# A change to a kernel

A Trainium2 kernel in raw Bass. Each change is traced through the code before it is run; then its result is given, and at the end why.

## The inputs

From the reference program:

~~~python
D_MODEL = 1024
BATCH = 1
SEQ = 1024
DEPTH = 1
DEC_BATCH = 8
DEC_SEQ = 16
PAST_LEN = 512
CHUNK = 64
Q_BLOCK = 128
EPS = 1e-6
D_FF = 2816
MLA_HEADS = 8
Q_LORA = 384
KV_LORA = 256
NOPE_DIM = 64
ROPE_DIM = 32
MLA_V_DIM = 64
ROPE_THETA = 10000.0
FOX_HEADS = 8
FOX_HEAD_DIM = 64
FOX_W = FOX_HEADS * FOX_HEAD_DIM
MIX_W = MLA_HEADS * MLA_V_DIM + FOX_W
IN_COLS = Q_LORA + KV_LORA + ROPE_DIM + 3 * FOX_W + FOX_HEADS
kernel_name = "mla_fox_macaron_streaming_step"
_drawn_inputs = setup_inputs
def setup_inputs(seed: int = 0) -> dict:
    key = jax.random.key(seed)
    ks = jax.random.split(key, 32)
    f32 = jnp.float32
    def nrm(k, shape, scale=1.0):
        return jax.random.normal(k, shape, f32) * scale
    def gain(k, n):
        return 1.0 + 0.02 * jax.random.normal(k, (DEPTH, n), f32)
    return {
        "x_prompt": nrm(ks[0], (BATCH, SEQ, D_MODEL)),
        "x_sample": nrm(ks[1], (DEC_BATCH, DEC_SEQ, D_MODEL)),
        "cache_mla_ckv": nrm(ks[2], (DEPTH, DEC_BATCH, PAST_LEN, KV_LORA)),
        "cache_mla_krope": nrm(ks[3], (DEPTH, DEC_BATCH, PAST_LEN, ROPE_DIM)),
        "cache_fox_k": nrm(ks[4], (DEPTH, DEC_BATCH, PAST_LEN, FOX_HEADS, FOX_HEAD_DIM)),
        "cache_fox_v": nrm(ks[5], (DEPTH, DEC_BATCH, PAST_LEN, FOX_HEADS, FOX_HEAD_DIM)),
        "cache_fox_logf": jax.nn.log_sigmoid(3.0 + nrm(ks[6], (DEPTH, DEC_BATCH, PAST_LEN, FOX_HEADS))),
        "g_ffn1_pre": gain(ks[7], D_MODEL),
        "g_ffn1_post": gain(ks[8], D_MODEL),
        "w_ffn1_gu": nrm(ks[9], (DEPTH, D_MODEL, 2 * D_FF), D_MODEL ** -0.5),
        "w_ffn1_down": nrm(ks[10], (DEPTH, D_FF, D_MODEL), D_FF ** -0.5),
        "g_mix_pre": gain(ks[11], D_MODEL),
        "g_mix_post": gain(ks[12], D_MODEL),
        "w_in": nrm(ks[13], (DEPTH, D_MODEL, IN_COLS), D_MODEL ** -0.5),
        "b_forget": 3.0 + 0.1 * nrm(ks[14], (DEPTH, FOX_HEADS)),
        "g_q_latent": gain(ks[15], Q_LORA),
        "w_q_up": nrm(ks[16], (DEPTH, Q_LORA, MLA_HEADS * (NOPE_DIM + ROPE_DIM)), Q_LORA ** -0.5),
        "g_kv_latent": gain(ks[17], KV_LORA),
        "w_kv_up": nrm(ks[18], (DEPTH, KV_LORA, MLA_HEADS * (NOPE_DIM + MLA_V_DIM)), KV_LORA ** -0.5),
        "w_out": nrm(ks[19], (DEPTH, MIX_W, D_MODEL), MIX_W ** -0.5),
        "g_ffn2_pre": gain(ks[20], D_MODEL),
        "g_ffn2_post": gain(ks[21], D_MODEL),
        "w_ffn2_gu": nrm(ks[22], (DEPTH, D_MODEL, 2 * D_FF), D_MODEL ** -0.5),
        "w_ffn2_down": nrm(ks[23], (DEPTH, D_FF, D_MODEL), D_FF ** -0.5),
    }
def setup_inputs(seed=0):
    import zlib
    import numpy as np
    out = dict(_drawn_inputs(seed))
    spreads = {}
    factors = {'g_ffn1_pre': 3.283,
     'g_ffn1_post': 4.945,
     'g_mix_post': 11.92,
     'g_q_latent': 8.0,
     'g_kv_latent': 3.02,
     'g_ffn2_pre': 21.505,
     'g_ffn2_post': 34.792,
     'cache_fox_logf': 4.089}
    for name, (base, spread) in spreads.items():
        noise = np.random.default_rng([zlib.crc32(name.encode()), seed]).standard_normal(out[name].shape)
        drawn = base * np.exp(spread * noise) if base else spread * noise
        out[name] = __import__('jax').numpy.asarray(drawn.astype(out[name].dtype))
    for name, factor in factors.items():
        out[name] = (out[name] * factor).astype(out[name].dtype)
    return out
~~~

## The kernel

This version passes the check below. Parts that the changes do not touch are left out, as marked.

~~~python
import numpy as np
import concourse.bass as bass
from concourse import mybir
from contextlib import ExitStack
F32, F32R, BF16 = mybir.dt.float32, mybir.dt.float32r, mybir.dt.bfloat16
ACT, ALU, AX = mybir.ActivationFunctionType, mybir.AluOpType, mybir.AxisListType
P = 128
D = 1024
KD = D // P
SEQ, DECB, DECT, PAST = 1024, 8, 16, 512
T = SEQ + DECB * DECT
TT = T // P
PT = SEQ // P
# ... lines 14 to 19 left out
HALF = 512
# ... lines 21 to 33 left out
    def sb(self, name, shape, dt=F32):
        return self.ctx.enter_context(self.nc.sbuf_tensor(f"{self.tag}_{name}", shape, dt))
    def ps(self, name, shape, dt=F32):
        return self.ctx.enter_context(self.nc.psum_tensor(f"{self.tag}_{name}", shape, dt))
    def sem(self, name):
        self.sems.append(self.ctx.enter_context(self.nc.semaphore(f"{self.tag}_{name}")))
        return self.sems[-1]
    def block(self):
        return self.nc.Block()
def plain(ap):
    return ap.bitcast(F32)
def split_product(pe, out, w_hi, w_lo, x_hi, x_lo, first, last):
    pe.matmul(out, w_hi, x_hi, start=first, stop=False)
    pe.matmul(out, w_hi, x_lo, start=False, stop=False)
    return pe.matmul(out, w_lo, x_hi, start=False, stop=last)
class Region:
    def __init__(self, nc, tag, start, size):
        self.nc, self.tag, self.at, self.end = nc, tag, start, start + size
# ... lines 52 to 57 left out
class Boundary:
    def __init__(self, k, name, acc, acc_ready, ident, xT_hi, xT_lo, post, pre, buffers, flips):
        self.acc, self.acc_ready, self.ident, self.xT_hi, self.xT_lo = acc, acc_ready, ident, xT_hi, xT_lo
# ... lines 61 to 111 left out
    def dve(self, dve, s):
# ... lines 113 to 117 left out
        if self.pre is not None and 0 <= t < TT:
            for h in range(2):
                cols = slice(t * P, t * P + P)
# ... lines 121 to 137 left out
    def add(self, eng, t):
# ... lines 139 to 386 left out
QL, KVL, ROPE, NOPE, VD = 384, 256, 32, 64, 64
H = 8
FW = H * 64
QW = NOPE + ROPE
IN_COLS = QL + KVL + ROPE + 3 * FW + H
FOX_AT = QL + KVL + ROPE
GATE_AT = IN_COLS - H
QC, KC = QL // P, KVL // P
KH = KD // 2
def load_in_group(sp, raw, w_in, columns, loaded):
    src = w_in.rearrange("(k p) n -> p k n", p=P)
    for h in range(2):
        at = 0
        for c0, w in columns:
            sp.dma_start(raw[h][:, :, at:at + w], src[:, h * KH:h * KH + KH, c0:c0 + w]).then_inc(loaded[h], 16)
            at += w
def input_projection(nc, tag, w_in, raw, raw_at, first_in, xT_hi, xT_lo, fox_rows, cq, ckv, gate):
    cols = [[(FOX_AT + n * FW, FW)] for n in range(3)] + [[(0, QL), (GATE_AT, H)], [(QL, KVL + ROPE)]]
    width = [sum(w for _, w in c) for c in cols]
    NG = len(cols)
    R = 3
    with Tools(nc, tag) as k:
        stage = k.sb("stage", [P, R, HALF])
# ... lines 410 to 412 left out
        hi = [k.sb(f"hi{h}", [P, KH, HALF], F32R) for h in range(2)]
        lo = [k.sb(f"lo{h}", [P, KH, HALF], F32R) for h in range(2)]
# ... lines 415 to 422 left out
        with k.block() as block:
            @block.sync
            def _(sp):
                for n in range(NG):
# ... lines 427 to 429 left out
                    if n < 3:
                        for t in range(TT):
                            sp.wait_ge(taken, R + n * TT + t + 1)
                            sp.dma_start(fox_rows[n, t * P:t * P + P, :], stage[:, t % R, :]).then_inc(stored[t % R], 16)
# ... lines 434 to 436 left out
            def _(act):
                for n in range(NG):
                    for c in range(KD):
                        h, kk = divmod(c, KH)
                        if kk == 0:
                            act.wait_ge(w_at[n][h], 16 * len(cols[n]))
                        if n:
                            act.wait_ge(piece_used, (n - 1) * (KD - 1) + c + 1) if c < KD - 1 else act.wait_ge(tile_ok, n * TT)
                        act.activation(hi[h][:, kk, 0:width[n]], raw[h][:, kk, 0:width[n]], ACT.Copy).then_inc(hi_ok, 1)
            @block.vector
            def _(dve):
                def split_low(n):
                    for c in range(KD):
                        h, kk = divmod(c, KH)
                        dve.wait_ge(hi_ok, n * KD + c + 1)
                        dve.tensor_tensor(lo[h][:, kk, 0:width[n]], raw[h][:, kk, 0:width[n]], plain(hi[h][:, kk, 0:width[n]]), ALU.subtract).then_inc(lo_ok, 1)
                dve.sem_inc(taken, R)
                split_low(0)
                for n in range(NG):
                    for t in range(TT):
# ... lines 457 to 459 left out
                        if n < 3:
                            if n or t >= R:
                                dve.wait_ge(stored[t % R], 16 * (n * TT // R + t // R))
                            dve.tensor_copy(stage[:, t % R, :], prod[:, t % R, :]).then_inc(taken, 1)
# ... lines 464 to 486 left out
def latents(nc, tag, ident, cq, ckv, gate, g_q, g_kv, b_forget, w_q_up, w_kv_up, cos_sin, q_rows, kv_rows, region, krope, logf, ckv_out, krope_out, logf_out):
    R = 3
    HQ = H * QW // 2
    with Tools(nc, tag) as k:
# ... lines 491 to 511 left out
        both = ((cq, QL, cqT_hi, cqT_lo, QC), (ckv, KVL, ckvT_hi, ckvT_lo, KC))
        def made_by(t):
            return 2 * (t + 1) + 2 * min(t + 1, PT)
        with k.block() as block:
# ... lines 516 to 531 left out
            def _(pool):
                pool.wait_ge(w_hi, 1)
                pool.tensor_tensor(q_lo[:, :, :], q_raw[:, :, :], plain(q_hi[:, :, :]), ALU.subtract).then_inc(w_q_lo, 1)
            @block.scalar
            def _(act):
                def evacuate(t):
                    for h in range(2):
                        n = made_by(t - 1) + h
                        act.wait_ge(made, n + 1)
                        act.activation(q_rows[:, t, h * HQ:h * HQ + HQ], prod[:, n % 4, 0:HQ], ACT.Copy).then_inc(taken, 1)
                    for h in range(2 if t < PT else 0):
                        n = made_by(t - 1) + 2 + h
                        act.wait_ge(made, n + 1)
                        act.activation(kv_rows[:, t, h * HALF:h * HALF + HALF], prod[:, n % 4, :], ACT.Copy).then_inc(taken, 1)
                def split_high(t):
                    for m, (_, _, hi, _, pieces) in enumerate(both):
# ... lines 548 to 550 left out
                        act.activation(hi[:, t % R, :, :], flip[:, (2 * t + m) % 4, 0:pieces * P].rearrange("p (k n) -> p k n", n=P), ACT.Copy).then_inc(hi_ok, 1)
                for t in range(TT + 2):
                    if t < TT:
                        if t:
                            act.wait_ge(squared, 2 * t)
                        for m, (rows, w, _, _, _) in enumerate(both):
                            act.activation(junk[:, m * QL:m * QL + w], rows[:, t, 0:w], ACT.Square, accum_out=ssq[:, t, m:m + 1]).then_inc(squared, 1)
                        act.wait_ge(mean_ok, 2 * t + 2)
                        act.activation(root[:, t, :], mean[:, t, :], ACT.Sqrt).then_inc(root_ok, 1)
                    for n, (raw, hi) in enumerate(((q_raw, q_hi), (kv_raw, kv_hi))):
                        if t == n:
                            act.wait_ge(w_at[n], 16)
                            act.activation(hi[:, :, :], raw[:, :, :], ACT.Copy).then_inc(w_hi, 1)
# ... lines 564 to 567 left out
                    if t == 5:
# ... lines 569 to 571 left out
                        act.activation(e[:, :, :], mag[:, :, :], ACT.Exp, scale=-1.0).then_inc(exped, 1)
# ... lines 573 to 575 left out
            def _(dve):
                def split_low(t):
                    for m, (_, _, hi, lo, pieces) in enumerate(both):
                        dve.wait_ge(hi_ok, 2 * t + m + 1)
                        dve.tensor_tensor(lo[:, t % R, :, :], flip[:, (2 * t + m) % 4, 0:pieces * P].rearrange("p (k n) -> p k n", n=P),
                                          plain(hi[:, t % R, :, :]), ALU.subtract).then_inc(lo_ok, 1)
                def rope(t):
# ... lines 583 to 585 left out
                    c = cs[:, t, 0, :].unsqueeze(1).broadcast_to([P, H, ROPE // 2])
                    s = cs[:, t, 1, :].unsqueeze(1).broadcast_to([P, H, ROPE // 2])
                    if t:
                        dve.wait_ge(roped, 2 * t)
                    for n, (x, y) in enumerate(((q1, c), (q2, s), (q1, s), (q2, c))):
                        last = dve.tensor_tensor(rot[:, n, :, :], x, y, ALU.mult)
                    last.then_inc(rotated, 1)
                    dve.wait_ge(rotated, t + 1)
                    dve.tensor_tensor(q1, rot[:, 0, :, :], rot[:, 1, :, :], ALU.subtract).then_inc(roped, 1)
                    dve.tensor_tensor(q2, rot[:, 2, :, :], rot[:, 3, :, :], ALU.add).then_inc(roped, 1)
                for t in range(TT + 2):
                    if t < TT:
                        dve.wait_ge(squared, 2 * t + 2)
                        for m, (_, w, _, _, _) in enumerate(both):
                            dve.tensor_scalar(mean[:, t, m:m + 1], ssq[:, t, m:m + 1], 1.0 / w, EPS, ALU.mult, ALU.add).then_inc(mean_ok, 1)
# ... lines 601 to 605 left out
                        for m, (rows, w, _, _, _) in enumerate(both):
                            gain = (gq_bc, gkv_bc)[m]
                            dve.scalar_tensor_tensor(rows[:, t, 0:w], rows[:, t, 0:w], rstd[:, t, m:m + 1], gain[:, :], ALU.mult, ALU.mult).then_inc(normed, 1)
                    if t == 1:
                        dve.wait_ge(w_hi, 2)
                        dve.tensor_tensor(kv_lo[:, :, :], kv_raw[:, :, :], plain(kv_hi[:, :, :]), ALU.subtract).then_inc(w_kv_lo, 1)
                    if 0 <= t - 1 < TT:
                        split_low(t - 1)
                    if t == 2:
                        c, s = cs[:, :, 0, :], cs[:, :, 1, :]
                        dve.tensor_tensor(rot_k[:, :, 0, :], x1, c, ALU.mult)
                        dve.tensor_tensor(rot_k[:, :, 1, :], x2, s, ALU.mult)
                        dve.tensor_tensor(rot_k[:, :, 2, :], x1, s, ALU.mult)
                        dve.tensor_tensor(rot_k[:, :, 3, :], x2, c, ALU.mult).then_inc(key_rotated, 1)
                        dve.wait_ge(key_rotated, 1)
                        dve.tensor_tensor(krope[:, :, 0:ROPE // 2], rot_k[:, :, 0, :], rot_k[:, :, 1, :], ALU.subtract).then_inc(key_roped, 1)
                        dve.tensor_tensor(krope[:, :, ROPE // 2:ROPE], rot_k[:, :, 2, :], rot_k[:, :, 3, :], ALU.add).then_inc(key_roped, 1)
                        dve.tensor_tensor(z[:, :, :], gate[:, :, :], bf_bc[:, :].unsqueeze(1).broadcast_to([P, TT, H]), ALU.add).then_inc(zed, 1)
                    if t == 7:
                        dve.wait_ge(lned, 1)
                        dve.scalar_tensor_tensor(logf[:, :, :], z[:, :, :], 0.0, lnp[:, :, :], ALU.min, ALU.subtract).then_inc(gated, 1)
# ... lines 627 to 629 left out
            def _(pe):
                def turn(t):
                    for m, (rows, _, _, _, pieces) in enumerate(both):
# ... lines 633 to 635 left out
                        for c in range(pieces):
                            last = pe.transpose(flip[:, (2 * t + m) % 4, c * P:c * P + P], rows[:, t, c * P:c * P + P], ident[:, :])
                        last.then_inc(flipped, 1)
                def up(t, m, w_hi_, w_lo_, width):
                    _, _, hi, lo, pieces = both[m]
                    pe.wait_ge(lo_ok, 2 * t + m + 1)
                    for h in range(2):
# ... lines 643 to 645 left out
                        for c in range(pieces):
                            last = split_product(pe, prod[:, n % 4, 0:width], hi[:, t % R, c, :], lo[:, t % R, c, :],
                                                 w_hi_[:, c, h * width:h * width + width], w_lo_[:, c, h * width:h * width + width], c == 0, c == pieces - 1)
                        last.then_inc(made, 1)
                turn(0)
                for t in range(TT):
                    if t + 1 < TT:
                        turn(t + 1)
# ... lines 654 to 658 left out
                    if t < PT:
                        up(t, 1, kv_hi, kv_lo, HALF)
PAIRS = H // 2
NM = 32 * 3
KROWS = NM + PT
HALVES = SEQ // HALF
HT = HALF // P
CHUNKS = [(h, t, max(h * HALF, t * P)) for h in range(HALVES) for t in range((h + 1) * HT)]
NCH = len(CHUNKS)
LAST_OF_HALF = [max(n for n, c in enumerate(CHUNKS) if c[0] == h) for h in range(HALVES)]
PREP_AT = {0: (0, 1), 1: (2, 3)}
MAX_AT = {2: (0, 1), 3: (2, 3), 4: (4,), 5: (5,), 6: (6,), 7: (7,)}
# ... lines 671 to 686 stand in the diff
        rough = k.ps("rough", [P, SEQ])
        turn = k.ps("turn", [P, 2, HALF])
        scores = k.ps("scores", [P, 2, HALF])
        out = k.ps("out", [P, HALVES, HT, P])
        cleared = k.sem("cleared")
        rows_cleared = k.sem("rows_cleared")
        maxima_hi = k.sem("maxima_hi")
        staged = k.sem("staged")
        v_staged = k.sem("v_staged")
        prepared = k.sem("prepared")
        prep_hi = k.sem("prep_hi")
        turn_out = [k.sem(f"turn_out{n}") for n in range(2)]
        rough_ready = k.sem("rough_ready")
        max_ok = k.sem("max_ok")
        rows_ready = k.sem("rows_ready")
        s_ready = k.sem("s_ready")
        exp_ok = k.sem("exp_ok")
# ... lines 704 to 714 stand in the diff
                load_next(sp)
            @block.gpsimd
            def _(pool):
# ... lines 718 to 723 stand in the diff
                    for b in range(2):
                        pool.wait_ge(prepared, i * (2 * PREP) + (b + 1) * PREP)
# ... lines 726 to 731 stand in the diff
                    _, _, c0 = CHUNKS[s]
                    w = HALF - c0 % HALF
                    act.wait_ge(s_ready, n * NCH + (s + 1))
                    act.activation(probs[:, s % 2, 0:w], scores[:, s % 2, 0:w], ACT.Exp).then_inc(exp_ok, 1)
                def preparation(n, b, step):
# ... lines 737 to 742 stand in the diff
                        act.wait_ge(rows_ready, n * HALVES + (g + 1))
                        act.activation(qT_hi[b][NM:KROWS, g * HALF:g * HALF + HALF], turn[0:PT, g % 2, :], ACT.Copy).then_inc(maxima_hi, 1)
                def head(n, b, follows):
                    for s in range(NCH):
                        if s + 1 < NCH:
                            exponent(n, b, s + 1)
                        elif follows:
# ... lines 750 to 759 stand in the diff
                        head(i * 2 + b, b, True)
                for b in range(2):
                    head(H - 2 + b, b, b == 0)
            @block.vector
            def _(dve):
                def preparation(n, b, step):
# ... lines 766 to 772 stand in the diff
                        dve.tensor_reduce(nmax[b][:, t, t:t + 1], rough[:, at:at + (t + 1) * P], axis=AX.X, op=ALU.max, negate=True).then_inc(max_ok, 1)
                    if step in ROWS_AT:
# ... lines 775 to 781 stand in the diff
                    dve.wait_ge(inverse_ok, n * HALVES + (h + 1))
                    dve.tensor_tensor(o_rows[:, h * HT:h * HT + HT, bass.ds(n * VD + o_at, VD)], out[:, h, :, 0:VD],
                                      inverse[:, b, h, :].unsqueeze(2).broadcast_to([P, HT, VD]), ALU.mult).then_inc(o_taken, 1)
                def head(n, b, follows):
                    for s in range(NCH):
                        if follows:
                            preparation(n + 1, 1 - b, s)
# ... lines 789 to 795 stand in the diff
                            dve.memset(plain(x[b][rows, :]), 0.0).then_inc(rows_cleared, 1)
                        else:
                            if NM > rows.start:
                                dve.memset(plain(x[b][rows.start:NM, :]), 0.0)
# ... lines 800 to 806 stand in the diff
                with dve.Fori(0, PAIRS - 1) as i:
                    for b in range(2):
                        head(i * 2 + b, b, True)
                for b in range(2):
                    head(H - 2 + b, b, b == 0)
            @block.tensor
            def _(pe):
                pe.sem_inc(prepared, 2 * PREP)
                pe.sem_inc(exp_ok, 2)
                pe.sem_inc(pv_ok, 2 * NCH)
                for free in (*turn_out, max_ok):
                    pe.sem_inc(free, 1)
                pe.sem_inc(o_taken, HALVES)
                def preparation(n, b, step):
                    for r in PREP_AT.get(step, ()):
                        st, _, _ = prep_parts(b, r)
                        if r == 0:
                            pe.wait_ge(staged, n * stage_ops + stage_ops)
                        pe.wait_ge(turn_out[r % 2], n * PASS + (r // 2 + 1))
                        for c in range(HT):
                            last = pe.transpose(turn[0:kdim, r % 2, c * P:c * P + P], st[:, r // 2 * HT + c, :], ident[:, :])
                        last.then_inc(prepared, 1)
                    for t in MAX_AT.get(step, ()):
                        if t == 0:
                            for bank in range(2):
                                pe.wait_ge(turn_out[bank], n * PASS + (1 + PREP // 2))
                        pe.wait_ge(max_ok, n * PT + (1 + (0 if t < 2 else t - 1 if t < HT else t)))
                        at = t % 2 * HALF if t < HT else 0
                        cols = (t + 1) * P
                        for c0 in range(0, cols, HALF):
                            w = min(HALF, cols - c0)
                            diagonal = c0 + w == cols
                            last = pe.matmul(rough[:, at + c0:at + c0 + w], qT_hi[b][0:kdim, t * P:t * P + P], kT_hi[b][0:kdim, c0:c0 + w], start=True, stop=not diagonal)
                            if diagonal:
                                last = pe.matmul(rough[:, at + cols - P:at + cols], ident_bf[:, :], mask_bf, start=False, stop=True)
                        last.then_inc(rough_ready, 1)
                    if step in ROWS_AT:
                        g = ROWS_AT[step]
                        pe.wait_ge(turn_out[g % 2], n * PASS + PASS)
                        pe.wait_ge(max_ok, n * PT + (1 + (g + 1) * HT))
                        for c in range(HT):
                            last = pe.transpose(turn[0:PT, g % 2, c * P:c * P + P], nmax[b][:, g * HT + c, :], ident[:, :])
                        last.then_inc(rows_ready, 1)
                def score(n, b, s):
                    h, t, c0 = CHUNKS[s]
# ... lines 852 to 861 stand in the diff
                def head(n, b, follows):
                    for s, (h, t, c0) in enumerate(CHUNKS):
                        if s + 1 < NCH:
                            score(n, b, s + 1)
                        elif follows:
                            score(n + 1, 1 - b, 0)
                        if follows:
                            preparation(n + 1, 1 - b, s)
                        pe.wait_ge(exp_ok, n * NCH + (2 + s + 1))
                        if t == 0:
                            pe.wait_ge(o_taken, n * HALVES + (h + 1))
                        if s == 0:
                            pe.wait_ge(v_staged, n + 1)
                        for u in range(c0 // P, (h + 1) * HT):
# ... lines 876 to 886 stand in the diff
                for b in range(2):
                    head(H - 2 + b, b, b == 0)
def mla_prompt(nc, ident, ident_bf, mask_bf, q_rows, kv_rows, krope, o_rows, load_next):
    def stage(pool, n, q_st, k_st, done):
        pool.tensor_copy(q_st[:, :, :], q_rows[:, 0:PT, bass.ds(n * QW, QW)]).then_inc(done, 1)
        pool.tensor_copy(k_st[:, :, 0:NOPE], kv_rows[:, :, bass.ds(n * (NOPE + VD), NOPE)]).then_inc(done, 1)
        pool.tensor_copy(k_st[:, :, NOPE:QW], krope[:, 0:PT, :]).then_inc(done, 1)
    def v_of(n):
        return kv_rows[:, :, bass.ds(n * (NOPE + VD) + NOPE, VD)]
    prompt_attention(nc, "mla", ident, ident_bf, mask_bf, QW, QW ** -0.5, None, 0, stage, 3, v_of, o_rows, 0, load_next)
def load_fox_rows(sp, fox_rows, rows, loaded):
    for n in range(3):
        sp.dma_start(rows[n][:, :, :], fox_rows[n, 0:SEQ, :].rearrange("(t p) n -> p t n", p=P)).then_inc(loaded, 16)
def fox_prompt(nc, ident, ident_bf, mask_bf, tri, ones, logf, rows, loaded, o_rows, load_next):
    scale = 64 ** -0.5
    with Tools(nc, "decay") as k:
        q_decay = k.sb("q_decay", [P, PT, H, 2])
        k_decay = k.sb("k_decay", [P, PT, H, 2])
        with Tools(nc, "cumsum") as c:
            within = c.ps("within", [P, PT, H])
            totals = c.ps("totals", [P, PT, H])
            cum = c.sb("cum", [P, PT, H])
            cum_hi = c.sb("cum_hi", [P, PT, H], F32R)
            cum_lo = c.sb("cum_lo", [P, PT, H])
            before = c.sb("before", [P, PT, H])
            summed, step = c.sem("summed"), c.sem("step")
            with k.block() as block:
                @block.tensor
                def _(pe):
                    every = logf[:, 0:PT, :]
# ... lines 917 to 919 left out
                def _(dve):
                    dve.memset(before[:, 0, :], 0.0).then_inc(step, 1)
                    dve.wait_ge(summed, 1)
                    for t in range(1, PT):
                        dve.wait_ge(step, t)
                        dve.tensor_tensor(before[:, t, :], before[:, t - 1, :], totals[:, t - 1, :], ALU.add).then_inc(step, 1)
                    dve.wait_ge(step, PT)
                    dve.tensor_tensor(cum[:, :, :], within[:, :, :], before[:, :, :], ALU.add).then_inc(step, 1)
                    dve.wait_ge(step, PT + 1)
                    dve.tensor_copy(cum_hi[:, :, :], cum[:, :, :]).then_inc(step, 1)
                    dve.wait_ge(step, PT + 2)
                    dve.tensor_tensor(cum_lo[:, :, :], cum[:, :, :], plain(cum_hi[:, :, :]), ALU.subtract).then_inc(step, 1)
                    dve.wait_ge(step, PT + 3)
                    for n, part in enumerate((plain(cum_hi[:, :, :]), cum_lo[:, :, :])):
                        dve.tensor_scalar(q_decay[:, :, :, n], part, 1 / scale, None, ALU.mult)
# ... lines 935 to 948 stand in the diff
BH = DECB * H
assert BH == 64 and H * NEW == P and PAST % 64 == 0 and NEW <= 64
def load_setup_rows(sp, cache_logf, fox_rows, ckv_out, krope_out, w_kv_up, logf_out, s, rows_in):
    tail = slice(SEQ, T)
    for dst, src in ((s["logs_in"][:, :, :, :], cache_logf.rearrange("b (p r) h -> p b r h", r=CK)), (s["fq"][:, :], fox_rows[0, tail, :]),
                     (s["fk"][:, :], fox_rows[1, tail, :]), (s["cn"][:, :], ckv_out[tail, :]), (s["kn"][:, :], krope_out[tail, :]),
                     (s["w_kv"][:, :, :], w_kv_up.rearrange("(k p) n -> p k n", p=P)),
                     (s["new_logs"][:, :, :], logf_out[tail, :].rearrange("(b t) h -> t b h", t=NEW))):
        sp.dma_start(dst, src).then_inc(rows_in, 16)
def load_keys(sp, at, kr, fk, cache_krope, cache_fk, loaded):
    for dst, src in ((kr, cache_krope), (fk, cache_fk)):
        sp.dma_start(dst[:, :, :], cache_rows(src, at)).then_inc(loaded, 16)
def cache_rows(src, at):
    return src[at, :, :].rearrange("b (p r) n -> p (b r) n", r=CK)
def sample_setup(nc, ident, q_sample, select, rows_in, load_first_keys, s):
    with Tools(nc, "setup") as k:
# ... lines 965 to 974 left out
        with k.block() as block:
# ... lines 976 to 986 left out
            def _(pe):
# ... lines 988 to 992 left out
                for n, rows in ((1, fq), (2, fk)):
                    for c in range(4):
                        last = pe.transpose(flip[:, n, c * P:c * P + P], rows[:, c * P:c * P + P], ident[:, :])
# ... lines 996 to 1024 left out
            def _(dve):
# ... lines 1026 to 1031 left out
                for j in range(2):
                    for c in range(4):
                        src = flip[64 * j:64 * j + 64, 1, c * P:c * P + P].rearrange("p (b t) -> p b t", t=NEW)
                        last = dve.tensor_scalar(s["qbd"][64 * j:64 * j + 64, c, :, (2 * c + j) * NEW:(2 * c + j + 1) * NEW], src, 64 ** -0.5, None, ALU.mult)
# ... lines 1036 to 1042 left out
                for n in range(4, 8):
                    dve.wait_ge(flipped, n + 1)
                    hs = slice(n % 2 * 4, n % 2 * 4 + 4)
# ... lines 1046 to 1052 left out
                for n in range(12, 16):
                    dve.wait_ge(flipped, n + 1)
                    c, hs = (n - 12) // 2, slice(n % 2 * 4, n % 2 * 4 + 4)
# ... lines 1056 to 1058 left out
                dve.tensor_tensor_scan(cum[:, :], ones[:, :], logs[:, :], 0.0, ALU.mult, ALU.add).then_inc(scanned, 1)
                dve.wait_ge(scanned, 1)
                dve.tensor_scalar(s["aug_r"][0:BH, :], cum[:, :], -1.0, None, ALU.mult)
# ... lines 1062 to 1066 left out
                dve.tensor_tensor(grid, grid, s["l_new"][BH:P, :].unsqueeze(1).broadcast_to([BH, BH, NEW]), ALU.mult)
def sample_attention(nc, ident, ident_bf, mask_bf, head_pick, s, cache_ckv, cache_krope, cache_fk, cache_fv, fox_rows, ckv_out, o_rows, prompt_rows, prompt_loaded, keys_in):
    with Tools(nc, "dec") as k:
# ... lines 1070 to 1090 left out
        scores = k.ps("scores", [P, 3 * HALF])
# ... lines 1092 to 1095 left out
        span = [scores[:, mla_at:mla_at + KEYS], scores[:, fox_at:fox_at + KEYS]]
# ... lines 1097 to 1118 left out
        with k.block() as block:
            @block.sync
            def _(sp):
                def values(i, b):
                    sp.wait_ge(pv_ok, i * 4 + (2 * b + 2))
                    sp.dma_start(fv[b][:, :, :], cache_rows(cache_fv, bass.ds(i * 2 + b, 1))).then_inc(values_in[b], 16)
# ... lines 1125 to 1127 left out
                with sp.Fori(0, DECB // 2 - 1) as i:
                    for b in range(2):
# ... lines 1130 to 1133 left out
                        sp.dma_start(ckv_in[b][:, :, :], cache_rows(cache_ckv, bass.ds(i * 2 + (b + 2), 1))).then_inc(keys_in[b], 16)
# ... lines 1135 to 1137 left out
            def _(pool):
                with pool.Fori(0, DECB // 2) as i:
                    for b in range(2):
                        n = i * 2 + b
                        pool.wait_ge(s_ready, i * 4 + (2 * b + 2))
                        pool.tensor_copy(qc[b][:, :, :].unsqueeze(2), s["qcT"][:, :, bass.ds(n, 1), :, :].rearrange("p c b h t -> p c b (h t)")).then_inc(staged, 1)
                        pool.tensor_copy(qr[b][:, :].unsqueeze(1), s["qrT"][:, bass.ds(n, 1), :, :].rearrange("p b h t -> p b (h t)")).then_inc(staged, 1)
                        pool.tensor_copy(qf[b][:, :, :].unsqueeze(2), s["qbd"][:, :, bass.ds(n, 1), :]).then_inc(staged, 1)
                        pool.tensor_copy(qa[b][:, :].unsqueeze(1), s["aug_l"][:, bass.ds(n, 1), :]).then_inc(staged, 1)
# ... lines 1147 to 1153 left out
            def _(act):
# ... lines 1155 to 1160 left out
                def exponents(i2, b):
                    act.wait_ge(max_ok, i2 * 4 + (2 * b + 2))
                    for m in range(2):
                        act.activation(p_sb[m][:, :], span[m], ACT.Exp, bias=nmax[:, b, m:m + 1],
                                       scale=QW ** -0.5 if m == 0 else 1.0, accum_out=total[:, b, m:m + 1]).then_inc(exp_ok, 1)
# ... lines 1166 to 1187 left out
            def _(dve):
                def maxima(i2, b):
                    for m in range(2):
                        dve.wait_ge(s_ready, i2 * 4 + (4 + 2 * b + m + 1))
                        dve.tensor_reduce(nmax[:, b, m:m + 1], span[m], axis=AX.X, op=ALU.max, negate=True).then_inc(max_ok if m else raw_max, 1)
                        if m == 0:
                            dve.wait_ge(raw_max, i2 * 2 + (b + 1))
                            dve.tensor_scalar(nmax[:, b, 0:1], nmax[:, b, 0:1], QW ** -0.5, None, ALU.mult).then_inc(max_ok, 1)
                def outputs(i, b):
# ... lines 1197 to 1201 left out
                    dve.tensor_scalar(o_mla[:, bass.ds(n, 1), :], out_bank[0][:, 0:KVL].unsqueeze(1), inverse[:, b, 0:1], None, ALU.mult).then_inc(mla_taken, 1)
                    dve.wait_ge(pv_ok, n2 + (4 + 2))
                    dve.wait_ge(folded_ok, n + 1)
                    dve.tensor_tensor(picked[:, :, :], o_ps[:, :].rearrange("p (h d) -> p h d", h=H), head_pick.unsqueeze(2).broadcast_to([P, H, 64]), ALU.mult).then_inc(fox_taken, 1)
                    dve.wait_ge(fox_taken, n + 2)
                    dve.tensor_reduce(folded[:, :], picked[:, :, :].rearrange("p h d -> p d h"), axis=AX.X, op=ALU.add).then_inc(picked_ok, 1)
                    dve.wait_ge(picked_ok, n + 1)
                    dve.tensor_scalar(o_fox[:, bass.ds(n, 1), :], folded[:, :].unsqueeze(1), inverse[:, b, 1:2], None, ALU.mult).then_inc(folded_ok, 1)
# ... lines 1210 to 1222 left out
            def _(pe):
# ... lines 1224 to 1258 left out
                def stream(i, b, follows):
# ... lines 1260 to 1276 left out
                    for m in range(2):
# ... lines 1278 to 1280 left out
                        rows, new_rows, w = (ckv[b], cn[b], KVL) if m == 0 else (fv[b], vn[b], FW)
# ... lines 1282 to 1335 left out
def output_projection(nc, tag, ident, w_out, raw, raw_at, w_at, xT_hi, xT_lo, acc, post, pre, load_next):
    with Tools(nc, tag) as k:
        hi = k.sb("hi", [P, KD, D], F32R)
        lo = k.sb("lo", [P, KD, D], F32R)
# ... lines 1340 to 1357 left out
        with k.block() as block:
# ... lines 1359 to 1409 left out
            def _(pe):
                def turn(t):
# ... lines 1412 to 1436 left out
def layer(nc, x_prompt, x_sample, cache_ckv, cache_krope, cache_fk, cache_fv, cache_logf, g1_pre, g1_post, w1_gu, w1_down,
# ... lines 1438 to 1445 left out
    with Tools(nc, "all") as k:
        ident = k.sb("ident", [P, P])
        ident_bf = k.sb("ident_bf", [P, P], BF16)
        mask_bf = k.sb("mask_bf", [P, 2 * P + NEW], BF16)
# ... lines 1450 to 1533 left out
def kernel(**inputs):
# ... lines 1535 to 1567 left out
    y, ckv, krope, fox, logf = (r[f"out_{n}"] for n in outs)
    results = [y[:SEQ].reshape(1, SEQ, D), y[SEQ:].reshape(DECB, DECT, D)]
    for rows, lead in ((slice(0, SEQ), (1, 1, SEQ)), (slice(SEQ, T), (1, DECB, DECT))):
# ... lines 1571 to 1573 left out
~~~

## The check

Each version is built for the chip and then run in the instruction-level simulator with its race detector on. The run must end, and the outputs must be finite and agree with the reference within bounds. A version can fail by a data race, a semaphore race, a deadlock, NaN or inf, wrong values, a read of memory that it has not written, or a refusal by the build. The simulator fills memory that was never written with NaN and refuses most reads of bytes that still belong to an earlier tile.

## Change 1, to the kernel above

~~~diff
--- before.py
+++ after.py
@@ -671,16 +671,22 @@
 ROWS_AT = {8: 0, 9: 1}
 PREP = 4
 PASS = PREP // 2 + 1
+DOUBLES = 4
 assert NCH % 2 == 0 and KROWS <= P and HALVES == 2
-def prompt_attention(nc, tag, ident, ident_bf, mask_bf, kdim, scale, loaded, load_count, stage_head, stage_ops, v_of, o_rows, o_at, load_next):
+def prompt_attention(nc, tag, ident, ident_bf, mask_bf, kdim, scale, loaded, load_count, stage_head, stage_ops, v_of, o_rows, o_at, load_next, stacked=False):
     with Tools(nc, tag) as k:
         q_st = [k.sb(f"q_st{b}", [P, PT, kdim]) for b in range(2)]
         k_st = [k.sb(f"k_st{b}", [P, PT, kdim]) for b in range(2)]
         v_st = [k.sb(f"v_st{b}", [P, PT, VD + 1]) for b in range(2)]
         qT_hi = [k.sb(f"qT_hi{b}", [KROWS, SEQ], F32R) for b in range(2)]
-        qT_lo = [k.sb(f"qT_lo{b}", [KROWS, SEQ], F32R) for b in range(2)]
         kT_hi = [k.sb(f"kT_hi{b}", [KROWS, SEQ], F32R) for b in range(2)]
         kT_lo = [k.sb(f"kT_lo{b}", [KROWS, SEQ], F32R) for b in range(2)]
+        if stacked:
+            q_both = [k.sb(f"q_both{b}", [P, SEQ], F32R) for b in range(2)]
+            k_twice = [k.sb(f"k_twice{b}", [P, SEQ], F32R) for b in range(2)]
+            zero = k.sb("zero", [P, 1])
+        else:
+            qT_lo = [k.sb(f"qT_lo{b}", [KROWS, SEQ], F32R) for b in range(2)]
         nmax = [k.sb(f"nmax{b}", [P, PT, PT]) for b in range(2)]
         probs = k.sb("probs", [P, 2, HALF])
         inverse = k.sb("inverse", [P, 2, HALVES, HT])
@@ -704,11 +710,16 @@
         pv_ok = k.sem("pv_ok")
         inverse_ok = k.sem("inverse_ok")
         o_taken = k.sem("o_taken")
-        CLEARS = 2 * 2
+        doubled = k.sem("doubled")
+        CLEARS = 9 if stacked else 4
+        ROWS_CLEARED = 2 if stacked else 4
         def prep_parts(b, r):
-            st, hi, lo = (q_st, qT_hi, qT_lo) if r % 2 == 0 else (k_st, kT_hi, kT_lo)
             cols = slice(r // 2 * HALF, r // 2 * HALF + HALF)
-            return st[b], hi[b][0:kdim, cols], lo[b][0:kdim, cols]
+            if stacked:
+                st, hi, lo = (q_st, qT_hi, q_both[b][64:P, cols]) if r % 2 == 0 else (k_st, kT_hi, kT_lo[b][0:64, cols])
+            else:
+                st, hi, lo = (q_st, qT_hi, qT_lo[b][0:kdim, cols]) if r % 2 == 0 else (k_st, kT_hi, kT_lo[b][0:kdim, cols])
+            return st[b], hi[b][0:kdim, cols], lo
         with k.block() as block:
             @block.sync
             def _(sp):
@@ -718,6 +729,13 @@
                 for b in range(2):
                     pool.memset(nmax[b][:, :, :], 0.0).then_inc(cleared, 1)
                     pool.memset(v_st[b][:, :, VD:VD + 1], 1.0).then_inc(cleared, 1)
+                    if stacked:
+                        pool.memset(q_st[b][:, :, 64:64 + PT], 0.0).then_inc(cleared, 1)
+                        pool.memset(k_st[b][:, :, 64:64 + PT], 1.0).then_inc(cleared, 1)
+                if stacked:
+                    pool.memset(zero[:, :], 0.0).then_inc(cleared, 1)
+                    pool.wait_ge(cleared, CLEARS)
+                    pool.wait_ge(rows_cleared, 2 * ROWS_CLEARED)
                 if load_count:
                     pool.wait_ge(loaded, load_count * 16)
                 with pool.Fori(0, PAIRS) as i:
@@ -726,6 +744,11 @@
                         stage_head(pool, i * 2 + b, q_st[b], k_st[b], staged)
                         pool.wait_ge(pv_ok, i * (2 * NCH) + (b + 1) * NCH)
                         pool.tensor_copy(v_st[b][:, :, 0:VD], v_of(i * 2 + b)).then_inc(v_staged, 1)
+                        for h in range(HALVES if stacked else 0):
+                            cols = slice(h * HALF, h * HALF + HALF)
+                            pool.wait_ge(prep_hi, i * (2 * PREP) + (b * PREP + 2 * h + 2))
+                            pool.tensor_tensor(k_twice[b][0:64, cols], plain(kT_hi[b][0:64, cols]), zero[0:64, :].broadcast_to([64, HALF]), ALU.add).then_inc(doubled, 1)
+                            pool.tensor_copy(q_both[b][0:64, cols], plain(qT_hi[b][0:64, cols])).then_inc(doubled, 1)
             @block.scalar
             def _(act):
                 def exponent(n, b, s):
@@ -737,6 +760,9 @@
                     for r in PREP_AT.get(step, ()):
                         _, hi, _ = prep_parts(b, r)
                         act.wait_ge(prepared, n * PREP + (2 * PREP + r + 1))
+                        if stacked and r % 2:
+                            act.activation(k_twice[b][64:P, r // 2 * HALF:r // 2 * HALF + HALF], turn[0:64, r % 2, :], ACT.Copy)
+                            act.activation(kT_lo[b][64:kdim, r // 2 * HALF:r // 2 * HALF + HALF], turn[64:kdim, r % 2, :], ACT.Copy)
                         act.activation(hi, turn[0:kdim, r % 2, :], ACT.Copy, scale=scale if r % 2 == 0 else 1.0).then_inc(prep_hi, 1)
                     if step in ROWS_AT:
                         g = ROWS_AT[step]
@@ -750,10 +776,10 @@
                             exponent(n + 1, 1 - b, 0)
                         if follows:
                             preparation(n + 1, 1 - b, s)
-                act.wait_ge(rows_cleared, 4)
+                act.wait_ge(rows_cleared, ROWS_CLEARED)
                 for step in range(NCH):
                     preparation(0, 0, step)
-                act.wait_ge(rows_cleared, 8)
+                act.wait_ge(rows_cleared, 2 * ROWS_CLEARED)
                 exponent(0, 0, 0)
                 with act.Fori(0, PAIRS - 1) as i:
                     for b in range(2):
@@ -766,7 +792,8 @@
                     for r in PREP_AT.get(step, ()):
                         _, hi, lo = prep_parts(b, r)
                         dve.wait_ge(prep_hi, n * PREP + (r + 1))
-                        dve.scalar_tensor_tensor(lo, turn[0:kdim, r % 2, :], scale if r % 2 == 0 else 1.0, plain(hi), ALU.mult, ALU.subtract).then_inc(turn_out[r % 2], 1)
+                        rows = 64 if stacked else kdim
+                        dve.scalar_tensor_tensor(lo, turn[0:rows, r % 2, :], scale if r % 2 == 0 else 1.0, plain(hi[0:rows, :]), ALU.mult, ALU.subtract).then_inc(turn_out[r % 2], 1)
                     for t in MAX_AT.get(step, ()):
                         at = t % 2 * HALF if t < HT else 0
                         dve.wait_ge(rough_ready, n * PT + (t + 1))
@@ -775,7 +802,8 @@
                         g = ROWS_AT[step]
                         cols = slice(g * HALF, g * HALF + HALF)
                         dve.wait_ge(maxima_hi, n * HALVES + (g + 1))
-                        dve.tensor_tensor(qT_lo[b][NM:KROWS, cols], turn[0:PT, g % 2, :], plain(qT_hi[b][NM:KROWS, cols]), ALU.subtract).then_inc(turn_out[g % 2], 1)
+                        maxima_lo = qT_hi[b][64:64 + PT, cols] if stacked else qT_lo[b][NM:KROWS, cols]
+                        dve.tensor_tensor(maxima_lo, turn[0:PT, g % 2, :], plain(qT_hi[b][NM:KROWS, cols]), ALU.subtract).then_inc(turn_out[g % 2], 1)
                 def normalise(n, b, h):
                     dve.wait_ge(pv_ok, n * NCH + (2 * NCH + LAST_OF_HALF[h] + 1))
                     dve.reciprocal(inverse[:, b, h, :].unsqueeze(2), out[:, h, :, VD:VD + 1]).then_inc(inverse_ok, 1)
@@ -789,7 +817,13 @@
                         for h in range(HALVES):
                             if s == min(LAST_OF_HALF[h] + 1, NCH - 1):
                                 normalise(n, b, h)
+                def clear_stacked(b):
+                    dve.memset(plain(qT_hi[b][64:KROWS, :]), 0.0).then_inc(rows_cleared, 1)
+                    dve.memset(plain(kT_lo[b][64:NM, :]), 0.0)
+                    dve.memset(plain(kT_lo[b][NM:KROWS, :]), 1.0).then_inc(rows_cleared, 1)
                 def clear(b):
+                    if stacked:
+                        return clear_stacked(b)
                     for x in (qT_hi, qT_lo, kT_lo, kT_hi):
                         rows = slice(kdim // 32 * 32, KROWS)
                         if x is not kT_hi:
@@ -800,7 +834,7 @@
                             dve.memset(plain(x[b][NM:KROWS, :]), 1.0).then_inc(rows_cleared, 1)
                 clear(0)
                 clear(1)
-                dve.wait_ge(rows_cleared, 8)
+                dve.wait_ge(rows_cleared, 2 * ROWS_CLEARED)
                 dve.wait_ge(cleared, CLEARS)
                 for step in range(NCH):
                     preparation(0, 0, step)
@@ -852,10 +886,16 @@
                     w = (h + 1) * HALF - c0
                     if s == 0 or h != CHUNKS[s - 1][0]:
                         pe.wait_ge(turn_out[h % 2], n * PASS + (1 + PASS))
+                        if stacked:
+                            pe.wait_ge(doubled, n * DOUBLES + (h + 1) * DOUBLES // 2)
                     pe.wait_ge(exp_ok, n * NCH + (s + 1))
                     diagonal = c0 == t * P
-                    last = split_product(pe, scores[:, s % 2, 0:w], kT_hi[b][:, t * P:t * P + P], kT_lo[b][:, t * P:t * P + P],
-                                         qT_hi[b][:, c0:c0 + w], qT_lo[b][:, c0:c0 + w], True, not diagonal)
+                    if stacked:
+                        pe.matmul(scores[:, s % 2, 0:w], k_twice[b][:, t * P:t * P + P], q_both[b][:, c0:c0 + w], start=True, stop=False)
+                        last = pe.matmul(scores[:, s % 2, 0:w], kT_lo[b][:, t * P:t * P + P], qT_hi[b][:, c0:c0 + w], start=False, stop=not diagonal)
+                    else:
+                        last = split_product(pe, scores[:, s % 2, 0:w], kT_hi[b][:, t * P:t * P + P], kT_lo[b][:, t * P:t * P + P],
+                                             qT_hi[b][:, c0:c0 + w], qT_lo[b][:, c0:c0 + w], True, not diagonal)
                     if diagonal:
                         last = pe.matmul(scores[:, s % 2, 0:P], mask_bf, ident_bf[:, :], start=False, stop=True)
                     last.then_inc(s_ready, 1)
@@ -876,11 +916,11 @@
                             last = pe.matmul(out[:, h, u % HT, 0:VD + 1], probs[:, s % 2, u * P - c0:u * P - c0 + P], v_st[b][:, t, :], start=(t == 0 and u == c0 // P), stop=(s in LAST_OF_HALF))
                         last.then_inc(pv_ok, 1)
                 pe.wait_ge(cleared, CLEARS)
-                pe.wait_ge(rows_cleared, 4)
+                pe.wait_ge(rows_cleared, ROWS_CLEARED)
                 for step in range(NCH):
                     preparation(0, 0, step)
                 score(0, 0, 0)
-                pe.wait_ge(rows_cleared, 8)
+                pe.wait_ge(rows_cleared, 2 * ROWS_CLEARED)
                 with pe.Fori(0, PAIRS - 1) as i:
                     for b in range(2):
                         head(i * 2 + b, b, True)
@@ -935,14 +975,14 @@
                         dve.tensor_scalar(k_decay[:, :, :, n], part, -1.0, None, ALU.mult)
         def stage(pool, n, q_st, k_st, done):
             pool.tensor_copy(q_st[:, :, 0:64], rows[0][:, :, bass.ds(n * 64, 64)]).then_inc(done, 1)
-            pool.tensor_copy(q_st[:, :, 64:66].unsqueeze(2), q_decay[:, :, bass.ds(n, 1), :]).then_inc(done, 1)
-            pool.memset(q_st[:, :, 66:68], 1 / scale).then_inc(done, 1)
+            pool.tensor_copy(q_st[:, :, 72:74].unsqueeze(2), q_decay[:, :, bass.ds(n, 1), :]).then_inc(done, 1)
+            pool.memset(q_st[:, :, 74:76], 1 / scale).then_inc(done, 1)
             pool.tensor_copy(k_st[:, :, 0:64], rows[1][:, :, bass.ds(n * 64, 64)]).then_inc(done, 1)
-            pool.memset(k_st[:, :, 64:66], 1.0).then_inc(done, 1)
-            pool.tensor_copy(k_st[:, :, 66:68].unsqueeze(2), k_decay[:, :, bass.ds(n, 1), :]).then_inc(done, 1)
+            pool.memset(k_st[:, :, 72:74], 1.0).then_inc(done, 1)
+            pool.tensor_copy(k_st[:, :, 74:76].unsqueeze(2), k_decay[:, :, bass.ds(n, 1), :]).then_inc(done, 1)
         def v_of(n):
             return rows[2][:, :, bass.ds(n * VD, VD)]
-        prompt_attention(nc, "fox", ident, ident_bf, mask_bf, 68, scale, loaded, 3, stage, 6, v_of, o_rows, H * VD, load_next)
+        prompt_attention(nc, "fox", ident, ident_bf, mask_bf, 64 + PT + 4, scale, loaded, 3, stage, 6, v_of, o_rows, H * VD, load_next, stacked=True)
 NEW = DECT
 CK = PAST // P
 KEYS = PAST + NEW
~~~

### Trace

1. Hunks in order.
- `DOUBLES = 4`, argument `stacked`. New `q_both`, `k_twice` [128,1024] F32R twice each, `zero`; no `qT_lo` when stacked.
- Semaphore `doubled`; `CLEARS` 9 or 4; `ROWS_CLEARED` 2 or 4; `prep_parts` returns new `lo` slices.
- Pool: memsets of staging columns 64:72 and `zero`, waits, four doubling operations per head.
- ACT: two extra copies out of `turn` for odd r; `rows_cleared` thresholds.
- DVE: `lo` over 64 rows; `maxima_lo` into `qT_hi[64:72]`; `clear_stacked`.
- PE: `doubled` wait, two products instead of three, thresholds.
- Fox staging moves decay columns to 72:76; kdim becomes 64+8+4 = 76.

2. Does the MLA call change? With `stacked=False`, `prep_parts` returns the old slices, `rows = kdim` = 96, `CLEARS` 4 and `ROWS_CLEARED` 4 restore the waits 4 and 8, and the Pool doubling loop is `range(0)`. `doubled` is neither incremented nor awaited. MLA computes as before.

3. Who writes every staged column for fox? Head staging writes 0:64, 72:74 and 74:76 in both tiles. Columns 64:72 come from `pool.memset(q_st[b][:, :, 64:64 + PT], 0.0)` and the 1.0 memset for `k_st`. PE waits `cleared` at 9 before its first transpose. Increments: 4 per b, twice, plus `zero`, which is 9. The count is met, and all 76 columns hold data.

4. Is the algebra intact? First product: `k_twice` rows 0:64 and 64:128 both hold k_hi; `q_both` holds q_hi and q_lo. It gives k_hi·(q_hi+q_lo). Second product, 104 rows:
- 0:64 is k_lo·q_hi.
- 64:72 is 1·maxima_lo.
- 72:74 is 1·(q_decay·scale).
- 74:76 is k_decay·(1/scale·scale) = k_decay.
- 76:96 is 0·0.
- 96:104 is 1·maxima_hi.

Every former term is present except lo·lo and the low half of the decay columns. Those columns already hold `cum_hi`, rounded, and the small residue `cum_lo`; scale is 1/8, a power of two. The dropped part is a rounding of a residue.

5. Does the rough maximum see stale low maxima in rows 64:72? ACT writes `hi` over rows 0:76 during steps 0 and 1, putting zero in 64:72 from the staged zeros. Rough matmuls run at steps 2 to 7 over `[0:kdim]`. `maxima_lo` lands at steps 8 and 9, after `maxima_hi`, which follows `rows_ready`, which PE gives after all rough matmuls. For the next head in that buffer ACT rewrites the zeros first. The overwrite is therefore in the right phase.

6. Rows never written? `kT_lo`: DVE writes 0:64, ACT 64:76, the memset 64:96 gives zeros and 96:104 ones. `qT_hi`: ACT writes 0:76, the memset zeros 64:104, ACT writes 96:104. `kT_hi` rows 76:104 are not cleared, but its readers stop at 76 (rough) or 64 (Pool and DVE). `k_twice` and `q_both` are filled in halves: ACT or DVE on 64:128, Pool on 0:64. No NaN source appears.

7. Is ACT's unsignalled pair ordered? `k_twice[64:P]` and `kT_lo[64:kdim]` carry no increment; the following `hi` activation increments `prep_hi`. The Trainium skill (PSUM page) says the ScalarE queue is strict FIFO, and attaches completion to the increment on an engine instruction. DVE waits `prep_hi`, then increments `turn_out`; PE's score waits `turn_out[h % 2]` at 3n+4, whose last increment is the `maxima_lo` subtraction, after all four low splits on DVE. So k data from bank 1 is also covered for h=0. The extra reads of `turn` finish before `prep_hi`, hence before PE refills the bank.

8. `doubled`, n=0: Pool gives k h0, q h0 (2), k h1, q h1 (4). Score waits 2 for h=0 and 4 for h=1. Head 3: 14 and 16. Head 7: 30 and 32, total 8·4 = 32. Pool waits `prep_hi` at 4n+2 and 4n+4; r=0,1 fill columns 0:512 and r=2,3 fill 512:1024. Chunks with h=0 read keys t<4 only. Both halves match.

9. Can Pool's longer iteration close a cycle? Head n's Pool order is: wait `prepared` (n+1)·PREP with a seed of 2·PREP, stage, wait `pv_ok` (n+1)·NCH with a seed of 2·NCH (heads through n-2 done), copy v, wait `prep_hi`, double. PE needs `doubled` of n at the end of head n-1, when n-2 is done and preparation n has run. Staging n+1 then precedes PE's `staged` wait at step 0 of head n. For n=0 the seed opens `pv_ok`, and preparation 0 needs only `rows_cleared` from DVE and `cleared` from Pool. Pool's wait of 4 on `rows_cleared` depends only on DVE memsets. Head 7 has no later staging. No cycle.

10. WAR on reused buffers: could Pool or ACT overwrite `k_twice[b]` while head n-2 still scores? Preparation n's transposes follow all of head n-2's scores on PE, whose matmuls complete in program order; `prepared` gates ACT, and `prep_hi` gates Pool and DVE. Conversely, could ACT overwrite `kT_hi` while Pool reads it? Score n waited `doubled` before PE prepared n+2. Closed both ways.

11. Concurrent accesses to `qT_hi[b]`: Pool reads 0:64 possibly while DVE writes 64:72 or ACT writes 96:104. The partitions are disjoint, so no bytes are shared.

12. `rows_cleared`: `clear_stacked` increments after its first and third memsets. A value of 2 means all of buffer 0 is cleared on the in-order Vector queue; 4 means both. ACT and PE use 2 before preparation 0 and 4 before head 0.

13. Operand legality. Starts are 0, 64 and 96, with counts 64, 12, 40, 32, 8, 76, 104 and 128. `turn` at 0 to output at 64 resembles the existing shift 0 to 96. Pool touches only SBUF; its inputs `kT_hi[0:64]` and `zero[0:64]` both start at 0 with 512 columns. The DVE subtractions have one SBUF and one PSUM input. F32R outputs come from ACT, DVE and Pool compute instructions. `zero` is finished by the `cleared` wait before Pool reads it.

14. Space: q/k doubles add 16384 bytes, staging 1024, `zero` a few; 8192 go away. Net is about 9 KiB per partition. The lines with the surrounding allocations are left out, so the total cannot be formed.

15. Forecast: no fault follows from the printed lines. The riskiest access is PE reading `k_twice` and `q_both`, filled by three engines; `pe.wait_ge(doubled, ...)` with the `turn_out` wait closes it. What remains is unseen space and the cross-partition operands. The run is expected to pass.

Verdict before the run: it passes the check (chance of passing: 84 in 100).

### Result

The version passed the check. It also gave the right result on a Trainium2 chip.

## Why change 1 passed

A near version failed with a data race:

~~~text
RaceCondition: Serialization hazard (Pool instruction with Q7 core 4 reading SBUF partitions 64-79 then Pool instruction with Q7 core 0 reading SBUF partitions 64-79): the earlier instruction is Pool instruction #134 and engine Pool is only synchronized with Pool instructions through #133 when the current instruction issues; two Q7 cores both reading, or both writing, the same 16 SBUF partitions at the same time can corrupt data and hang the Pool engine (seen on trn2 hardware). Make the Pool engine wait for the earlier instruction's completion before it issues the current one.
Earlier instruction:
[cut]
~~~

From that version to this one:

~~~diff
--- before.py
+++ after.py
@@ -672,5 +672,5 @@
 PREP = 4
 PASS = PREP // 2 + 1
-DOUBLES = 6
+DOUBLES = 4
 assert NCH % 2 == 0 and KROWS <= P and HALVES == 2
 def prompt_attention(nc, tag, ident, ident_bf, mask_bf, kdim, scale, loaded, load_count, stage_head, stage_ops, v_of, o_rows, o_at, load_next, stacked=False):
@@ -749,5 +749,4 @@
                             pool.wait_ge(prep_hi, i * (2 * PREP) + (b * PREP + 2 * h + 2))
                             pool.tensor_tensor(k_twice[b][0:64, cols], plain(kT_hi[b][0:64, cols]), zero[0:64, :].broadcast_to([64, HALF]), ALU.add).then_inc(doubled, 1)
-                            pool.tensor_copy(kT_lo[b][64:kdim, cols], plain(kT_hi[b][64:kdim, cols])).then_inc(doubled, 1)
                             pool.tensor_copy(q_both[b][0:64, cols], plain(qT_hi[b][0:64, cols])).then_inc(doubled, 1)
             @block.scalar
@@ -764,4 +763,5 @@
                         if stacked and r % 2:
                             act.activation(k_twice[b][64:P, r // 2 * HALF:r // 2 * HALF + HALF], turn[0:64, r % 2, :], ACT.Copy)
+                            act.activation(kT_lo[b][64:kdim, r // 2 * HALF:r // 2 * HALF + HALF], turn[64:kdim, r % 2, :], ACT.Copy)
                         act.activation(hi, turn[0:kdim, r % 2, :], ACT.Copy, scale=scale if r % 2 == 0 else 1.0).then_inc(prep_hi, 1)
                     if step in ROWS_AT:
~~~

The riskiest place is the new Pool work on partial partition ranges. In this version both doubling operations use `[0:64, cols]` for every operand, `zero[0:64, :]` included. They start at partition 0, and so do the printed full-height Pool copies, so each core meets the same 16 partitions in all of them.

The near version also had Pool run `pool.tensor_copy(kT_lo[b][64:kdim, cols], plain(kT_hi[b][64:kdim, cols]))`. Cores count from the operand's start, so core 0 read partitions 64-79 there. A full-height Pool instruction starting at 0 has core 4 read those partitions. Nothing made Pool wait for #134 to complete; it was synchronized only through #133. The message does not give the source lines of the pair. The later one is the `kT_lo` copy, the only printed Pool instruction with an input that starts at partition 64; #134 is likely `pool.tensor_copy(v_st[b][:, :, 0:VD], v_of(i * 2 + b))`.

The deciding rule, no two unsynchronized cores both reading, or both writing, the same 16 partitions, comes from the message. The Trainium skill (GPSIMD Engine Reference) adds that consecutive Pool instructions are not a barrier between cores. Here ACT writes `kT_lo[b][64:kdim, ...]` from `turn[64:kdim, r % 2, :]` before the `prep_hi` increment, and `DOUBLES` is 4, matching Pool's four increments per head.

The trace in hindsight. The forecast was right, but the real Pool risk was not closed. Steps 7 to 10 hold for the other orderings, except for one clause of step 9: ACT's unsignalled writes sit under `prep_hi`, and the `doubled` thresholds (2 and 4, 14 and 16, 30 and 32) recount correctly. Step 13 noted that Pool's inputs "both start at 0" but tied this only to legality; no step compared the cores of consecutive Pool instructions.

Step 4 is false in "Every former term is present except lo·lo": `split_product` has only hi·hi, hi·lo and lo·hi, so no lo·lo term existed to lose. Step 9 is false in "preparation 0 needs only `rows_cleared` from DVE and `cleared` from Pool": PE also waits `staged` at `r == 0`. Pool's staging of head 0 waits for no part of that preparation, so the conclusion of no cycle stands. Step 14 rested on left-out allocations. The result settles the space doubt, and the chip run the cross-partition ACT copies.

To carry over. When a change adds Pool compute instructions on part of the partitions, compare each operand's start partition with those of neighbouring Pool instructions.
